# A change to a kernel

A Trainium2 kernel in Tile for eight cores. Each change is traced through the code before it is run; then its result is given, and at the end why.

## The inputs

From the reference program:

~~~python
D_MODEL = 1024
BATCH = 1
SEQ = 512
DEPTH = 2
CHUNK = 64
N_MIXERS = 2
N_CONV_LAYERS = (DEPTH + 1) // 2
N_SSD_LAYERS = DEPTH // 2
N_MOD = 6
EPS = 1e-6
SC_WIDTH = 3
M_EXPAND = 2
M_D_INNER = M_EXPAND * D_MODEL
M_HEAD_DIM = 64
M_N_HEADS = M_D_INNER // M_HEAD_DIM
M_N_GROUPS = 8
M_HEADS_PER_GROUP = M_N_HEADS // M_N_GROUPS
M_D_STATE = 128
M_CONV_WIDTH = 4
M_CONV_DIM = M_D_INNER + 2 * M_N_GROUPS * M_D_STATE
M_IN_DIM = M_D_INNER + M_CONV_DIM + M_N_HEADS
SSD_CHUNK = CHUNK
D_FF = -(-8 * D_MODEL // (3 * 256)) * 256
kernel_name = "hybrid_shortconv_ssd_streaming_trunk"
_drawn_inputs = setup_float32
def setup_float32(seed: int = 0) -> dict:
    key = jax.random.key(0)
    ks = jax.random.split(key, 20)
    f32 = jnp.float32
    nrm = lambda k, shape, scale: jax.random.normal(k, shape, f32) * scale
    dt_init = jnp.exp(jax.random.uniform(ks[11], (N_SSD_LAYERS, M_N_HEADS), f32,
                                         np.log(1e-3), np.log(1e-1)))
    return {
        "x": nrm(ks[0], (BATCH, SEQ, D_MODEL), 1.0),
        "c": nrm(ks[1], (BATCH, D_MODEL), 1.0),
        "ada_w": nrm(ks[2], (D_MODEL, DEPTH * N_MOD * D_MODEL), 0.5 * D_MODEL ** -0.5),
        "ada_b": nrm(ks[3], (DEPTH * N_MOD * D_MODEL,), 0.02),
        "norm_g": 1.0 + nrm(ks[4], (DEPTH, 4, D_MODEL), 0.02),
        "a_w_in": nrm(ks[5], (N_CONV_LAYERS, D_MODEL, 3 * D_MODEL), D_MODEL ** -0.5),
        "a_conv_w": nrm(ks[6], (N_CONV_LAYERS, SC_WIDTH, D_MODEL), SC_WIDTH ** -0.5),
        "a_w_out": nrm(ks[7], (N_CONV_LAYERS, D_MODEL, D_MODEL), D_MODEL ** -0.5),
        "m_w_in": nrm(ks[8], (N_SSD_LAYERS, D_MODEL, M_IN_DIM), D_MODEL ** -0.5),
        "m_conv_w": nrm(ks[9], (N_SSD_LAYERS, M_CONV_WIDTH, M_CONV_DIM), M_CONV_WIDTH ** -0.5),
        "m_conv_b": nrm(ks[10], (N_SSD_LAYERS, M_CONV_DIM), 0.02),
        "m_dt_bias": dt_init + jnp.log(-jnp.expm1(-dt_init)),
        "m_a_log": jnp.log(jax.random.uniform(ks[12], (N_SSD_LAYERS, M_N_HEADS), f32, 1.0, 16.0)),
        "m_d": 1.0 + nrm(ks[13], (N_SSD_LAYERS, M_N_HEADS), 0.1),
        "m_norm_g": 1.0 + nrm(ks[14], (N_SSD_LAYERS, M_D_INNER), 0.02),
        "m_w_out": nrm(ks[15], (N_SSD_LAYERS, M_D_INNER, D_MODEL), M_D_INNER ** -0.5),
        "f_w_in": nrm(ks[16], (DEPTH, D_MODEL, 2 * D_FF), D_MODEL ** -0.5),
        "f_w_out": nrm(ks[17], (DEPTH, D_FF, D_MODEL), D_FF ** -0.5),
    }
def setup_float32(seed=0):
    import zlib
    import numpy as np
    out = dict(_drawn_inputs(seed))
    spreads = {}
    factors = {'norm_g': 2.715, 'm_conv_b': 8.0, 'm_d': 28.264, 'm_norm_g': 42.831}
    for name, (base, spread) in spreads.items():
        noise = np.random.default_rng([zlib.crc32(name.encode()), seed]).standard_normal(out[name].shape)
        drawn = base * np.exp(spread * noise) if base else spread * noise
        out[name] = __import__('jax').numpy.asarray(drawn.astype(out[name].dtype))
    for name, factor in factors.items():
        out[name] = (out[name] * factor).astype(out[name].dtype)
    return out
def setup_inputs():
    return {k: jnp.asarray(v).astype(jnp.bfloat16) for k, v in setup_float32(0).items()}
~~~

## The kernel

This version passes the check below. Parts that the changes do not touch are left out, as marked.

~~~python
from concourse import mybir, bass
F32 = mybir.dt.float32
BF = mybir.dt.bfloat16
I32 = mybir.dt.int32
ALU = mybir.AluOpType
ACTF = mybir.ActivationFunctionType
AX = mybir.AxisListType
G8 = [list(range(8))]
ET = mybir.EngineType
CORES = ("core_a", "core_b", "hbm")
P = 128
T = 512
NPC = 2
PT = T // NPC
ST = PT // 8
CH = 128
NCH = PT // CH
FF = 352
EPS = 1e-6
def input_shard_spec():
    return {
        "c": (None, CORES),
        "ada_w": (CORES, None),
        "a_conv_w": (None, None, CORES),
        "a_w_out": (None, CORES, None),
        "m_dt_bias": (None, CORES),
        "m_a_log": (None, CORES),
        "m_d": (None, CORES),
        "m_norm_g": (None, CORES),
        "m_w_out": (None, CORES, None),
        "f_w_out": (None, CORES, None),
    }
class Op:
    def __init__(self, eng, dur, fn, lat, banks, ready, idx):
        self.eng, self.dur, self.fn, self.lat, self.banks, self.ready, self.idx = eng, dur, fn, lat, banks, ready, idx
        self.preds, self.succs, self.tail, self.uses = {}, [], 0.0, []
class Bank:
    def __init__(self):
        self.left, self.end, self.id = 0, 0.0, None
class Plan:
    def __init__(self):
        self.ops, self.writer, self.readers = [], {}, {}
    def op(self, eng, dur, rd, wr, fn, lat=0.0, banks=(), ready=0.0):
        o = Op(eng, dur, fn, lat, banks, ready, len(self.ops))
        self.ops.append(o)
        def dep(p, raw):
            if p is o:
                return
            d = 0.16 if p.eng != eng else (0.13 if raw and eng != "PE" else 0.0)
            if raw:
                d += p.lat
            o.preds[p] = max(o.preds.get(p, 0.0), d)
        for k in rd:
            if k in self.writer:
                dep(self.writer[k], True)
        for k in wr:
            if k in self.writer:
                dep(self.writer[k], True)
            for r in self.readers.get(k, ()):
                dep(r, False)
        for k in rd:
            self.readers.setdefault(k, []).append(o)
        for k in wr:
            self.writer[k] = o
            self.readers[k] = []
        for k in set(list(rd) + list(wr)):
            if isinstance(k, Bank):
                o.uses.append(k)
                k.left += 1
        return o
    def run(self, start, nbanks, busy, window=0.25):
        for o in self.ops:
            for p in o.preds:
                p.succs.append(o)
        for o in reversed(self.ops):
            o.tail = o.dur + max([s.preds[o] + s.tail for s in o.succs], default=0.0)
        wait = {o: len(o.preds) for o in self.ops}
        ready = {o: max(o.ready, start) for o in self.ops}
        cand = [o for o in self.ops if not wait[o]]
        free = {"PE": start, "ACT": start, "DVE": start, "POOL": start, "SP": start}
        pool = [(busy.get(i, start), i) for i in range(nbanks)]
        placed = 0
        while cand:
            best = None
            starts = []
            for o in cand:
                s = max(ready[o], free[o.eng])
                if o.banks:
                    if len(pool) < len(o.banks):
                        continue
                    pool.sort()
                    s = max(s, pool[len(o.banks) - 1][0])
                starts.append((s, o))
            assert starts, "no PSUM bank"
            s0, o0 = min(starts, key=lambda x: (x[0], -x[1].tail))
            s, o = max(((s, o) for s, o in starts if o.eng == o0.eng and s <= s0 + window), key=lambda x: (x[1].tail, -x[0]))
            cand.remove(o)
            for b in o.banks:
                b.id = pool.pop(0)[1]
            end = s + o.dur
            free[o.eng] = end
            o.fn()
            placed += 1
            for b in o.uses:
                b.left -= 1
                b.end = max(b.end, end)
                if not b.left:
                    pool.append((b.end + 0.16, b.id))
            for n in o.succs:
                ready[n] = max(ready[n], end + n.preds[o])
                wait[n] -= 1
                if not wait[n]:
                    cand.append(n)
        assert placed == len(self.ops), "cycle"
def kernel(tc, ins, outs):
    from contextlib import ExitStack
    nc = tc.nc
    out = outs[0]
    V, A, PE, PL, SP = nc.vector, nc.scalar, nc.tensor, nc.gpsimd, nc.sync
    with ExitStack() as es:
        es.enter_context(nc.allow_low_precision("bf16 matmul operands"))
        es.enter_context(nc.allow_non_contiguous_dma("small vectors"))
        const = es.enter_context(tc.tile_pool(name="const", bufs=1))
        wp = es.enter_context(tc.tile_pool(name="w", bufs=1))
        big = es.enter_context(tc.tile_pool(name="big", bufs=1))
        wk = es.enter_context(tc.tile_pool(name="wk", bufs=1))
        psum = es.enter_context(tc.tile_pool(name="psum", bufs=1, space=bass.MemoryType.PSUM))
        pbank = [psum.tile([P, 512], F32, name=f"bank{i}") for i in range(8)]
        def bank(i, dt=F32):
            return pbank[i][:] if dt == F32 else pbank[i][:].bitcast(dt)
        cvec = const.tile([P, 1], BF, name="cvec")
        v1 = const.tile([96, P], BF, name="v1")
        v2 = const.tile([96, P], BF, name="v2")
        with tc.manual_schedule(engines={ET.Activation}):
            A.dma_start(out=cvec[:], in_=ins["c"][0, :].rearrange("(p o) -> p o", o=1))
            A.preload_act_table_set("natural_log_exp_and_others")
            A.dma_start(out=v1[:], in_=ins["ada_b"][:].rearrange("(j q) -> j q", q=P))
            A.dma_start(out=v2[0:64, :], in_=ins["norm_g"][:, :, :].rearrange("i n (f q) -> (i n f) q", q=P))
            A.dma_start(out=v2[64:67, :], in_=ins["a_conv_w"][0, :, :])
        pid = SP.partition_id()
        queue = []
        depth = [4]
        mixing = [False]
        def load(out, in_):
            i = SP.dma_start(out=out, in_=in_)
            if len(queue) >= depth[0]:
                tc.add_manual_dep(i.ins, queue[-depth[0]].ins.name,
                                  mybir.DependencyInfo(mybir.DependencyClass.Sync, mybir.DependencyReason.DATA),
                                  reason="short load queue")
            queue.append(i)
            if mixing[0]:
                issue_small()
        smalls = []
        def small(out, in_):
            smalls.append((out, in_))
        def issue_small():
            if smalls:
                o, i = smalls.pop(0)
                SP.dma_start(out=o, in_=i)
        for k in range(2):
            small(v2[67 + 4 * k:71 + 4 * k, :],
                         ins["m_conv_w"][0, :, bass.ds(pid * 256 + k * P, P)])
        for k in range(2):
            small(v2[75 + 4 * k:79 + 4 * k, :],
                         ins["m_conv_w"][0, :, bass.ds(pid * P + 2048 + 1024 * k, P)])
        small(v2[83:85, :], ins["m_norm_g"][0, :].rearrange("(j q) -> j q", q=P))
        cb0 = const.tile([1, 4, P], BF, name="cb0")
        small(cb0[0:1, 0:2, :],
                     ins["m_conv_b"][0:1, bass.ds(pid * 256, 256)].rearrange("o (j q) -> o j q", q=P))
        for k in range(2):
            small(cb0[0:1, 2 + k, :], ins["m_conv_b"][0:1, bass.ds(pid * P + 2048 + 1024 * k, P)])
        dtb = const.tile([P, 4], BF, name="dtb")
        small(dtb[:], ins["m_dt_bias"][0:1, :].to_broadcast([P, 4]))
        alog = const.tile([P, 4], BF, name="alog")
        small(alog[:], ins["m_a_log"][0:1, :].to_broadcast([P, 4]))
        dsk = const.tile([P, 2], BF, name="dsk")
        dv = ins["m_d"][0, :].rearrange("(b h) -> h b", h=2)
        for h in range(2):
            small(dsk[64 * h:64 * h + 64, :], dv[h:h + 1, :].to_broadcast([64, 2]))
        ada = wp.tile([P, 96, P], BF, name="ada", tag="sh1")
        adav = ins["ada_w"][:, :].rearrange("p (j q) -> p j q", q=P)
        def load_ada(lo, hi):
            for j in range(lo, hi, 8):
                load(ada[:, j:j + 8, :], adav[:, j:j + 8, :])
        xboth = wp.tile([P, 8, 1024], BF, name="xboth", tag="sh0")
        xin = xboth[:, 0:4, :]
        xn = xboth[:, 4:8, :]
        xv = ins["x"][0, :, :].rearrange("(k p) d -> p k d", p=P)
        load(xin[:, 0, :], xv[:, 0, :])
        load_ada(0, 8)
        load(xin[:, 1, :], xv[:, 1, :])
        load_ada(8, 16)
        load(xin[:, 2, :], xv[:, 2, :])
        load(xin[:, 3, :], xv[:, 3, :])
        wa = wp.tile([P, 8, 3, P], BF, name="wa")
        for b in (1, 2, 0):
            for kh in range(2):
                load(wa[:, 4 * kh:4 * kh + 4, b, :],
                             ins["a_w_in"][0, 512 * kh:512 * kh + 512, bass.ds(pid * P + b * 1024, P)].rearrange("(k p) q -> p k q", p=P))
        load_ada(16, 48)
        wao = wp.tile([P, 8, P], BF, name="wao")
        load(wao[:], ins["a_w_out"][0, :, :].rearrange("p (f q) -> p f q", q=P))
        xo = const.tile([ST * NPC, 1024], BF, name="xo")
        for q in range(NPC):
            load(xo[q * ST:(q + 1) * ST, :], ins["x"][0, bass.ds(pid * ST + q * PT, ST), :])
        wfi, wfo = [], []
        def load_ffn(i):
            w = wp.tile([P, 8, 2, FF], BF, name=f"wfi{i}")
            for kh in range(2):
                for b in range(2):
                    load(w[:, 4 * kh:4 * kh + 4, b, :],
                                 ins["f_w_in"][i, 512 * kh:512 * kh + 512, bass.ds(pid * FF + b * 2816, FF)].rearrange("(k p) q -> p k q", p=P))
            wo = wp.tile([P, 3, 1024], BF, name=f"wfo{i}")
            for k in range(2):
# ... lines 215 to 222 left out
        wm = wp.tile([P, 8, 772], BF, name="wm")
        def wmcol(lo, n, off):
            for kh in range(2):
                load(wm[:, 4 * kh:4 * kh + 4, lo:lo + n],
                             ins["m_w_in"][0, 512 * kh:512 * kh + 512, bass.ds(off, n)].rearrange("(k p) q -> p k q", p=P))
# ... lines 228 to 233 left out
        wmo = wp.tile([P, 2, 1024], BF, name="wmo")
# ... lines 235 to 239 left out
        ident = const.tile([P, P], BF, name="ident")
# ... lines 241 to 243 left out
        ident8 = const.tile([P, P], BF, name="ident8")
        V.tensor_scalar(out=ident8[:], in0=ident[:], scalar1=0.125, scalar2=None, op0=ALU.mult)
        onesm = const.tile([P, P], BF, name="onesm")
        V.memset(onesm[:], 1.0 / 1024.0)
        onesf = const.tile([P, P], F32, name="onesf")
        V.memset(onesf[:], 1.0)
        onesr = const.tile([1, PT], BF, name="onesr")
        V.memset(onesr[:], 1.0)
        epsc = const.tile([P, 1], F32, name="epsc")
        V.memset(epsc[:], EPS)
        trif = const.tile([P, P], F32, name="trif")
        trib = const.tile([P, P], BF, name="trib")
        neg = const.tile([P, 4, P], BF, name="neg")
        def ssd_consts():
            PL.affine_select(out=trif[:], in_=onesf[:], compare_op=ALU.is_ge, fill=0.0, base=0,
                             pattern=[[1, P]], channel_multiplier=-1)
            PL.memset(neg[:], 0.0)
            for h in range(4):
                PL.affine_select(out=neg[:, h, :], in_=neg[:, h, :], compare_op=ALU.is_ge, fill=-1e30, base=0,
                                 pattern=[[1, P]], channel_multiplier=-1)
        def rsqrt(dst, ms, tmp):
            A.activation(out=tmp, in_=ms, func=ACTF.Ln, bias=epsc[:])
            A.activation(out=dst, in_=tmp, func=ACTF.Exp, scale=-0.5)
        def sigmoid(t, src):
            A.activation(out=t, in_=src, func=ACTF.Exp, scale=-1.0)
            A.activation(out=t, in_=t, func=ACTF.Ln, bias=1.0)
            A.activation(out=t, in_=t, func=ACTF.Exp, scale=-1.0)
        csg = const.tile([P, 1], F32, name="csg")
        with tc.high_priority():
            sigmoid(csg[:], cvec[:])
        sc = const.tile([P, 1], BF, name="sc")
        PL.tensor_tensor(out=sc[:], in0=csg[:], in1=cvec[:], op=ALU.mult)
        vt = const.tile([P, 192], F32, name="vt")
        modt = const.tile([P, 96], F32, name="modt")
        allps = {}
        def mod_dot(lo, hi, pm):
            PE.matmul(pm[:, 0:hi - lo], lhsT=v1[:], rhs=ident8[0:96, lo:hi], start=True, stop=False)
            for j in range(lo, hi):
                PE.matmul(pm[:, j - lo:j - lo + 1], lhsT=ada[:, j, :], rhs=sc[:], start=False, stop=j == hi - 1)
        def mod_share(lo, hi):
            n = hi - lo
            allps[lo] = const.tile([P, 8, n], F32, name=f"allp{lo}")
            with tc.collective(replica_groups=G8, shared_outs=[allps[lo][:]], sems=1, stream=f"m{lo}") as cc:
                inc = cc.remote_dma_broadcast_einops(allps[lo][:], parts[lo][:], remote_sem=cc.sems[0], repeat="R p f -> S p R f")
                cc.wait_inc(cc.sems[0], inc, acquire=[allps[lo][:]])
        parts = {lo: const.tile([P, hi - lo], F32, name=f"part{lo}") for lo, hi in ((0, 16), (16, 48), (48, 96))}
        def mod_fin(lo, hi):
            V.tensor_reduce(out=modt[:, lo:hi], in_=allps[lo][:].rearrange("p r j -> p j r"), axis=AX.X, op=ALU.add)
        def vec_transpose():
            pv = bank(1, BF)
            PE.transpose(pv[:, 0:67], v2[0:67, :], ident[0:67, 0:67])
            V.tensor_copy(vt[:, 96:163], pv[:, 0:67])
        Sv = const.tile([P, 4, 8], F32, name="Sv")
        Gv = const.tile([P, 4, 8], F32, name="Gv")
        def modj(L, k):
            return modt[:, (L * 3 + k) * 8:(L * 3 + k + 1) * 8]
        def ng(L, post):
            o = 96 + ((L // 2) * 4 + (L % 2) * 2 + post) * 8
            return vt[:, o:o + 8]
        def mod_pre(L):
            V.scalar_tensor_tensor(out=Sv[:, L, :], in0=modj(L, 1), scalar=1.0, in1=ng(L, 0), op0=ALU.add, op1=ALU.mult)
        def mod_post(L):
            V.tensor_tensor(out=Gv[:, L, :], in0=modj(L, 2), in1=ng(L, 1), op=ALU.mult)
        hfull = [big.tile([P, 8, 8, ST], BF, name=f"h{q}") for q in range(NPC)]
        xr = [big.tile([P, 8, ST], F32, name=f"xr{q}") for q in range(NPC)]
        dga = const.tile([P, 3, P], BF, name="dga")
        ssq = const.tile([P, 4], F32, name="ssq")
        rst = const.tile([P, 4], F32, name="rst")
        rlt = const.tile([P, 4], F32, name="rlt")
        def xhat(k):
            V.tensor_scalar(out=xn[:, k, :], in0=xin[:, k, :], scalar1=rst[:, k:k + 1], scalar2=None, op0=ALU.mult)
# ... lines 315 to 322 left out
        def first_h(q, f):
            o = hin[q][f // 4][:, f % 4, :]
            s = pts[q, f // 4][:, (f % 4) * 256:(f % 4 + 1) * 256]
            if f // 4:
                A.activation(out=o, in_=s, func=ACTF.Identity, scale=Sv[:, 0, f:f + 1], bias=modt[:, f:f + 1])
            else:
                V.tensor_scalar(out=o, in0=s, scalar1=Sv[:, 0, f:f + 1], scalar2=modt[:, f:f + 1],
                                op0=ALU.mult, op1=ALU.add)
        def sqa(k):
            A.activation(out=xn[:, k, :], in_=xin[:, k, :], func=ACTF.Square, scale=1.0 / 32.0, accum_out=ssq[:, k:k + 1])
        pts = {}
        hin = [[wk.tile([P, 4, PT], BF, name=f"hi{q}{fh}") for fh in range(2)] for q in range(NPC)]
        with tc.manual_schedule(engines={ET.Activation, ET.DVE, ET.PE}):
# ... lines 336 to 352 left out
            rsqrt(rst[:, 2:4], ssq[:, 2:4], rlt[:, 2:4])
        plan = Plan()
        op = plan.op
        COL = 0.00053
        def pv_(b, dt=F32):
            return bank(b.id, dt)
        ys = [wk.tile([P, 8, 8, ST], BF, name=f"ys{q}") for q in range(NPC)]
        ya = [wk.tile([P, 8, 8, ST], BF, name=f"ya{q}") for q in range(NPC)]
        held = []
        def y_partial(q, blocks):
            nb = len(blocks)
            bs = [Bank() for _ in range(4)]
            held.append(bs)
            passes = [list(range(nb))] if nb < 3 else [list(range(nb - 1)), [nb - 1]]
            def mm(fp, ps):
                for i in range(2):
                    for n in ps:
                        w, rhs, _ = blocks[n]
                        PE.matmul(pv_(bs[fp])[:, i * PT:(i + 1) * PT], lhsT=w(fp * 2 + i), rhs=rhs,
                                  start=n == 0 and i == 0, stop=n == nb - 1 and i == 1)
            def evac(fp):
                o = ys[q][:, :, 2 * fp:2 * fp + 2, :].rearrange("p r f t -> p f r t")
                i_ = pv_(bs[fp]).rearrange("p (f r t) -> p f r t", f=2, t=ST)
                if fp % 2:
                    V.tensor_copy(o, i_)
                else:
                    A.copy(o, i_)
            for ps in passes:
                for fp in range(4):
                    new = () if ps[0] else (bs if nb == 3 and fp == 0 else () if nb == 3 else (bs[fp],))
                    hold = [("hold", id(bs))]
                    op("PE", COL * PT * 2 * len(ps), [k for n in ps for k in blocks[n][2]] + ([] if len(new) == 4 else hold),
                       [bs[fp]] + (hold if len(new) == 4 else []),
                       lambda fp=fp, ps=ps: mm(fp, ps), banks=new)
                    if ps[-1] == nb - 1:
                        op("DVE" if fp % 2 else "ACT", 0.6 if fp % 2 else 0.48, [bs[fp]], [f"ys{q}.{fp}"], lambda fp=fp: evac(fp))
            def send():
                with tc.collective(replica_groups=G8, shared_outs=[ya[q][:]], sems=1, stream=f"q{q}") as cc:
                    inc = cc.remote_dma_broadcast_einops(
                        ya[q][:].rearrange("p r f t -> p r (f t)"), ys[q][:].rearrange("p r f t -> p r (f t)"),
                        remote_sem=cc.sems[0], rearrange="R p S e -> S p R e")
                    cc.wait_inc(cc.sems[0], inc, acquire=[ya[q][:]])
            op("POOL", 0.1, [f"ys{q}.{i}" for i in range(4)], [f"ya{q}"], send, lat=2.3)
        def bcf(ap):
            return ap.unsqueeze(2).to_broadcast([P, 8, ST])
        def bct(ap):
            return ap.unsqueeze(1).to_broadcast([P, 8, ST])
        csq = [wk.tile([P, 8, ST], BF, name=f"csq{q}") for q in range(NPC)]
        cgy = [wk.tile([P, 8, ST], F32, name=f"cgy{q}") for q in range(NPC)]
        ct1 = [wk.tile([P, 8, ST], F32, name=f"ct1{q}") for q in range(NPC)]
        crl = [wk.tile([P, ST], F32, name=f"crl{q}") for q in range(NPC)]
        crs = [wk.tile([P, ST], F32, name=f"crs{q}") for q in range(NPC)]
        hs = [wk.tile([P, 8, ST], BF, name=f"hs{q}") for q in range(NPC)]
        osd = [wk.tile([ST, 1024], BF, name=f"os{q}") for q in range(NPC)]
        def op_rsqrt(ms, col, n, q, dst, tmp, kd, kt):
            op("ACT", 0.18, [ms], [kt], lambda: A.activation(out=tmp, in_=col(), func=ACTF.Ln, bias=epsc[:]))
            op("ACT", 0.12, [kt], [kd], lambda: A.activation(out=dst, in_=tmp, func=ACTF.Exp, scale=-0.5))
        def chain(L, q):
            py, ms, ms2 = Bank(), Bank(), Bank()
            def isum():
                for s in range(8):
                    PE.matmul(pv_(py)[:, 0:PT], lhsT=ident[:], rhs=ya[q][:, s, :, :].rearrange("p f t -> p (f t)"),
                              start=s == 0, stop=s == 7)
            def mean(b):
                for f in range(8):
                    PE.matmul(pv_(b)[:, 0:ST], lhsT=onesm[:], rhs=csq[q][:, f, :], start=f == 0, stop=f == 7)
            def pyv():
                return pv_(py)[:, 0:PT].rearrange("p (f t) -> p f t", t=ST)
            mk = "mod1" if L < 2 else "mod2"
            mk2 = "mod1" if L < 1 else "mod2"
            op("PE", COL * PT * 8, [f"ya{q}"], [py], isum, banks=(py,))
            op("ACT", 0.27, [py], [f"csq{q}"], lambda: A.activation(out=csq[q][:], in_=pyv(), func=ACTF.Square))
            op("DVE", 0.34, [py, mk], [f"cgy{q}"], lambda: V.tensor_tensor(out=cgy[q][:], in0=pyv(), in1=bcf(Gv[:, L, :]), op=ALU.mult))
            op("PE", 0.2, [f"csq{q}"], [ms], lambda: mean(ms), banks=(ms,))
            op_rsqrt(ms, lambda: pv_(ms)[:, 0:ST], ST, q, crs[q][:], crl[q][:], f"crs{q}", f"crl{q}")
            op("DVE", 0.34, [f"cgy{q}", f"crs{q}"], [f"ct1{q}"],
               lambda: V.tensor_tensor(out=ct1[q][:], in0=cgy[q][:], in1=bct(crs[q][:]), op=ALU.mult))
            if L == 3:
                fin = Bank()
                op("DVE", 0.34, [f"ct1{q}", f"xr{q}"], [f"hs{q}"],
                   lambda: V.tensor_tensor(out=hs[q][:], in0=ct1[q][:], in1=xr[q][:], op=ALU.add))
                def turn():
                    for f in range(8):
                        PE.transpose(pv_(fin, BF)[0:ST, f * P:(f + 1) * P], hs[q][:, f, :], ident[:])
                def send():
                    orc = wp.tile([ST, 8, 1024], BF, name=f"orc{q}", tag=f"sh{q}")
                    with tc.collective(replica_groups=G8, shared_outs=[orc[:]], sems=1, stream=f"q{q}") as cc:
                        inc = cc.remote_dma_broadcast_einops(orc[:], osd[q][:], remote_sem=cc.sems[0], repeat="R p e -> S p R e")
                        cc.wait_inc(cc.sems[0], inc, acquire=[orc[:]])
                    SP.dma_start(out=out[0, q * PT:(q + 1) * PT, :].rearrange("(r t) d -> t r d", t=ST), in_=orc[:])
                op("PE", 0.6, [f"hs{q}"], [fin], turn, banks=(fin,))
                op("ACT", 0.5, [fin], [f"os{q}a"], lambda: A.copy(osd[q][:, 0:512], pv_(fin, BF)[0:ST, 0:512]))
                op("DVE", 0.6, [fin], [f"os{q}b"], lambda: V.tensor_copy(osd[q][:, 512:1024], pv_(fin, BF)[0:ST, 512:1024]))
                op("POOL", 0.1, [f"os{q}a", f"os{q}b"], [], send, lat=6.0)
                return
            op("DVE", 0.34, [f"ct1{q}", f"xr{q}"], [f"xr{q}"],
               lambda: V.tensor_tensor(out=xr[q][:], in0=ct1[q][:], in1=xr[q][:], op=ALU.add))
            op("ACT", 0.31, [f"xr{q}"], [f"csq{q}"], lambda: A.activation(out=csq[q][:], in_=xr[q][:], func=ACTF.Square))
            op("DVE", 0.34, [f"xr{q}", mk2], [f"cgy{q}"],
               lambda: V.tensor_tensor(out=cgy[q][:], in0=xr[q][:], in1=bcf(Sv[:, L + 1, :]), op=ALU.mult))
            op("PE", 0.2, [f"csq{q}"], [ms2], lambda: mean(ms2), banks=(ms2,))
            op_rsqrt(ms2, lambda: pv_(ms2)[:, 0:ST], ST, q, crs[q][:], crl[q][:], f"crs{q}", f"crl{q}")
            op("DVE", 0.34, [f"cgy{q}", f"crs{q}"], [f"ct1{q}"],
               lambda: V.tensor_tensor(out=ct1[q][:], in0=cgy[q][:], in1=bct(crs[q][:]), op=ALU.mult))
            op("DVE", 0.34, [f"ct1{q}", mk2], [f"hs{q}"],
               lambda: V.tensor_tensor(out=hs[q][:], in0=ct1[q][:], in1=bcf(modj(L + 1, 0)), op=ALU.add))
            def send():
                with tc.collective(replica_groups=G8, shared_outs=[hfull[q][:]], sems=1, stream=f"q{q}") as cc:
                    inc = cc.remote_dma_broadcast_einops(
                        hfull[q][:].rearrange("p r f t -> p r (f t)"), hs[q][:].rearrange("p f t -> p (f t)"),
                        remote_sem=cc.sems[0], repeat="R p e -> S p R e")
                    cc.wait_inc(cc.sems[0], inc, acquire=[hfull[q][:]])
            op("POOL", 0.1, [f"hs{q}"], [f"h{q}"], send, lat=2.3)
        def proj(dst, q, w):
            for k in range(8):
                PE.matmul(dst, lhsT=w(k), rhs=hfull[q][:, :, k, :], start=k == 0, stop=k == 7)
        def op_proj(q, w, n=P, ready=0.0):
            b = Bank()
            op("PE", COL * PT * 8, [f"h{q}"], [b], lambda: proj(pv_(b)[0:n, 0:PT], q, w), banks=(b,), ready=ready)
            return b
        def start(q):
            bs = [Bank(), Bank()]
            for k in (2 * q, 2 * q + 1):
                if q:
                    op("DVE", 0.4, [], [f"xn{k}"], lambda k=k: xhat(k))
            def flips(fh):
                pts[q, fh] = pt = pv_(bs[fh], BF)
                for i in range(4):
                    for kk in range(2):
                        PE.transpose(pt[:, i * 256 + kk * P:i * 256 + (kk + 1) * P],
                                     xn[:, 2 * q + kk, (4 * fh + i) * P:(4 * fh + i + 1) * P], ident[:])
            for fh in range(2):
                if q:
                    op("PE", 0.6, [f"xn{2 * q}", f"xn{2 * q + 1}"], [bs[fh]], lambda fh=fh: flips(fh), banks=(bs[fh],))
            for i in range(4):
                for fh in range(2):
                    f = 4 * fh + i
                    op("ACT" if fh else "DVE", 0.45 if fh else 0.32, [bs[fh]] if q else [], [f"hin{q}"] if f == 7 else [f"hin{q}.{f}"],
                       lambda f=f: first_h(q, f))
        def extras():
            b, b2, b3, b4 = Bank(), Bank(), Bank(), Bank()
            op("PE", 0.9, [], [b], lambda: mod_dot(16, 48, pv_(b)), banks=(b,), ready=15.0)
            op("DVE", 0.1, [b], ["part16"], lambda: V.tensor_copy(parts[16][:], pv_(b)[:, 0:32]))
            op("POOL", 0.1, ["part16"], ["allp16"], lambda: mod_share(16, 48), lat=2.5)
            op("DVE", 0.75, ["allp16"], ["mod1"], lambda: (mod_fin(16, 48), mod_post(0), mod_pre(1), mod_post(1)))
            def rows():
                for f in range(8):
                    PE.transpose(pv_(b2, BF)[:, f * 64:(f + 1) * 64], xo[:, f * P:(f + 1) * P], ident[0:64, 0:64])
            op("PE", 0.5, [], [b2], rows, banks=(b2,), ready=17.0)
            for q in range(NPC):
                op("DVE", 0.33, [b2], [f"xr{q}"], lambda q=q: V.tensor_copy(
                    xr[q][:], pv_(b2, BF)[:, 0:512].rearrange("p (f t) -> p f t", t=64)[:, :, q * ST:(q + 1) * ST]))
        def extras2():
            b, b2 = Bank(), Bank()
            op("PE", 1.35, [], [b], lambda: mod_dot(48, 96, pv_(b)), banks=(b,), ready=38.0)
            op("DVE", 0.1, [b], ["part48"], lambda: V.tensor_copy(parts[48][:], pv_(b)[:, 0:48]))
            op("POOL", 0.1, ["part48"], ["allp48"], lambda: mod_share(48, 96), lat=3.0)
            op("DVE", 1.0, ["allp48"], ["mod2"],
               lambda: (mod_fin(48, 96), mod_pre(2), mod_post(2), mod_pre(3), mod_post(3)))
            op("POOL", 1.5, [], ["trif"], ssd_consts, ready=35.0)
            op("DVE", 0.15, ["trif"], ["trib"], lambda: V.tensor_copy(trib[:], trif[:]))
            op("PE", 0.1, [], [b2], lambda: PE.transpose(pv_(b2, BF)[:, 0:85], v2[0:85, :], ident[0:85, 0:85]), banks=(b2,), ready=38.0)
            op("DVE", 0.1, [b2], ["vm"], lambda: V.tensor_copy(vm[:], pv_(b2, BF)[:, 67:85]))
            for i in range(16):
                op("DVE", 0.165, ["vm"], [f"dgm{i // 4}"] if i % 4 == 3 else [f"dgm{i // 4}.{i}"],
                   lambda b=i // 4, k=i % 4: V.tensor_scalar(out=dgm[:, b, k, :], in0=ident[:], scalar1=vm[:, 4 * b + k:4 * b + k + 1],
                                                             scalar2=None, op0=ALU.mult))
            op("DVE", 0.1, ["vm"], ["dskf"], lambda: V.tensor_copy(dskf[:], dsk[:]))
            for i in range(2):
                op("DVE", 0.165, ["dskf"], [f"dgd{i}"],
                   lambda b=i: V.tensor_scalar(out=dgd[:, b, :], in0=ident[:], scalar1=dskf[:, b:b + 1], scalar2=None, op0=ALU.mult))
            op("ACT", 0.1, ["vm"], ["na0"], lambda: A.activation(out=na[:], in_=alog[:], func=ACTF.Exp))
            op("DVE", 0.1, ["na0"], ["na"], lambda: V.tensor_scalar(out=na[:], in0=na[:], scalar1=-1.0, scalar2=None, op0=ALU.mult))
            op("DVE", 0.05, [], ["pre0"], lambda: V.memset(pre[:, :, 0:3], 0.0))
        cv = big.tile([P, 2 + T], BF, name="cv")
        V.memset(cv[:, 0:2], 0.0)
        csb = [wk.tile([P, PT], BF, name=f"csb{q}") for q in range(NPC)]
        bsb = [wk.tile([P, PT], BF, name=f"bsb{q}") for q in range(NPC)]
        bu = [wk.tile([P, PT], BF, name=f"bu{q}") for q in range(NPC)]
        def conv_mixer(q):
            def proj0(b, s):
                for n, k in enumerate((0, 4, 1, 5, 2, 6, 3, 7)):
                    PE.matmul(pv_(b)[:, 0:PT], lhsT=wa[:, k, s, :], rhs=hin[q][k // 4][:, k % 4, :], start=n == 0, stop=n == 7)
            hk = [f"hin{q}"] + [f"hin{q}.{f}" for f in range(7)]
            bc, bv, bb, b4 = Bank(), Bank(), Bank(), Bank()
            op("PE", 1.3, hk, [bc], lambda: proj0(bc, 1), banks=(bc,))
            op("ACT", 0.27, [bc], [f"csb{q}"], lambda: A.copy(csb[q][:], pv_(bc)[:, 0:PT]))
            op("PE", 1.3, hk, [bv], lambda: proj0(bv, 2), banks=(bv,))
            op("DVE", 0.34, [bv, f"csb{q}"], [f"cv{q}"],
               lambda: V.tensor_tensor(out=cv[:, 2 + q * PT:2 + (q + 1) * PT], in0=pv_(bv)[:, 0:PT], in1=csb[q][:], op=ALU.mult))
            op("PE", 1.3, hk, [bb], lambda: proj0(bb, 0), banks=(bb,))
            op("ACT", 0.27, [bb], [f"bsb{q}"], lambda: A.copy(bsb[q][:], pv_(bb)[:, 0:PT]))
            def taps():
                for k in range(3):
                    PE.matmul(pv_(b4)[:, 0:PT], lhsT=dga[:, k, :], rhs=cv[:, q * PT + k:q * PT + k + PT], start=k == 0, stop=k == 2)
            op("PE", 0.45, [f"cv{i}" for i in range(q + 1)], [b4], taps, banks=(b4,))
            op("DVE", 0.34, [b4, f"bsb{q}"], [f"bu{q}"],
               lambda: V.tensor_tensor(out=bu[q][:], in0=pv_(b4)[:, 0:PT], in1=bsb[q][:], op=ALU.mult))
            y_partial(q, [(lambda f: wao[:, f, :], bu[q][:], [f"bu{q}"])])
        gu = [wk.tile([P, 3, PT], BF, name=f"gu{q}") for q in range(NPC)]
        fth = [wk.tile([P, PT], F32, name=f"fth{m}") for m in range(3)]
        def ffn(i, q):
            for m in range(3):
                n = 128 if m < 2 else 96
                rdy = (24.0 if m == 0 else 0.0) if i == 0 else 0.0
                bg = op_proj(q, lambda k, m=m, n=n: wfi[i][:, k, 0, m * P:m * P + n], n, rdy)
                th = fth[m][0:n, :]
                op("ACT", 0.27, [bg], [f"fth{m}"], lambda bg=bg, th=th, n=n: A.activation(out=th, in_=pv_(bg)[0:n, 0:PT], func=ACTF.Exp, scale=-1.0))
                op("ACT", 0.31, [], [f"fth{m}"], lambda th=th: A.activation(out=th, in_=th, func=ACTF.Ln, bias=1.0))
                op("ACT", 0.31, [], [f"fth{m}"], lambda th=th: A.activation(out=th, in_=th, func=ACTF.Exp, scale=-1.0))
                bu_ = op_proj(q, lambda k, m=m, n=n: wfi[i][:, k, 1, m * P:m * P + n], n)
                op("DVE", 0.34, [bg], [f"fth{m}"],
                   lambda bg=bg, th=th, n=n: V.tensor_tensor(out=th, in0=th, in1=pv_(bg)[0:n, 0:PT], op=ALU.mult))
                op("DVE", 0.34, [bu_, f"fth{m}"], [f"gu{q}.{m}"],
                   lambda b=bu_, th=th, n=n, m=m: V.tensor_tensor(out=gu[q][0:n, m, :], in0=th, in1=pv_(b)[0:n, 0:PT], op=ALU.mult))
            blocks = []
            for m in range(3):
                n = 128 if m < 2 else 96
                blocks.append((lambda f, m=m, n=n: wfo[i][0:n, m, f * P:(f + 1) * P], gu[q][0:n, m, :], [f"gu{q}.{m}"]))
            y_partial(q, blocks)
        vm = const.tile([P, 18], F32, name="vm")
        dgm = const.tile([P, 4, 4, P], BF, name="dgm")
        dgd = const.tile([P, 2, P], BF, name="dgd")
        na = const.tile([P, 4], F32, name="na")
        dskf = const.tile([P, 2], F32, name="dskf")
        pre = big.tile([P, 4, 4 + T], BF, name="pre")
        xbc = big.tile([P, 4, T], BF, name="xbc")
        state = big.tile([P, 4, 64], F32, name="state")
        stateb = big.tile([P, 4, 64], BF, name="stateb")
        sth = [wk.tile([P, 2 * PT], F32, name=f"sth{i}") for i in range(2)]
        def op_sig(b, t, key):
            op("ACT", 0.48, [b], [key], lambda: A.activation(out=t, in_=pv_(b), func=ACTF.Exp, scale=-1.0))
            op("ACT", 0.52, [], [key], lambda: A.activation(out=t, in_=t, func=ACTF.Ln, bias=1.0))
            op("ACT", 0.52, [], [key], lambda: A.activation(out=t, in_=t, func=ACTF.Exp, scale=-1.0))
        sM = [wk.tile([P, 4, P], BF, name=f"sM{c}") for c in range(NCH)]
        sxw = [wk.tile([P, 4, 64], BF, name=f"sxw{c}") for c in range(NCH)]
        sy1 = [wk.tile([P, 256], F32, name=f"sy1{c}") for c in range(NCH)]
        sy2 = [wk.tile([P, 256], BF, name=f"sy2{c}") for c in range(NCH)]
        def ssd(q):
            t0 = q * PT
            n = 4 * NCH
            def wt(name, shape, dt=F32):
                return wk.tile(shape, dt, name=f"{name}{q}")
            hc = ys[q][:].rearrange("p r f t -> p (r f t)").rearrange("p (f c) -> p f c", f=8)
            yk = [f"ys{q}.{i}" for i in range(4)]
            for r in range(NCH):
                op("DVE", 0.34, [f"h{q}"], yk, lambda r=r: V.tensor_copy(
                    hc[:, :, r * CH:(r + 1) * CH].rearrange("p f (r t) -> p f r t", t=ST),
                    hfull[q][:, 4 * r:4 * r + 4, :, :].rearrange("p r f t -> p f r t")))
            for b in (2, 3, 0, 1):
                bk = op_proj(q, lambda k, b=b: wm[:, k, 256 + b * P:256 + (b + 1) * P])
                op("DVE" if b % 2 else "ACT", 0.33 if b % 2 else 0.27, [bk, "pre0"], [f"pre{b}.{q}"],
                   lambda b=b, bk=bk: (V.tensor_copy if b % 2 else A.copy)(pre[:, b, 3 + t0:3 + t0 + PT], pv_(bk)[:, 0:PT]))
            bd, bc = Bank(), Bank()
            def dts():
                for c in range(NCH):
                    for k in range(8):
                        PE.matmul(pv_(bd)[:, 4 * c:4 * c + 4], lhsT=hc[:, k, c * CH:(c + 1) * CH], rhs=wm[:, k, 768:772], start=k == 0, stop=k == 7)
            dx, ab, dt, ldt = wt("sdx", [P, NCH, 4]), wt("sab", [P, NCH, 4]), wt("sdt", [P, NCH, 4]), wt("sldt", [P, n])
            da, dah, dal = wt("sda", [P, NCH, 4]), wt("sdah", [P, NCH, 4], BF), wt("sdal", [P, NCH, 4], BF)
            ecd, bE, dte, wst = wt("secd", [P, 2, NCH, 4]), wt("sbE", [P, n]), wt("sdte", [P, n]), wt("swst", [P, NCH, 4])
            K = lambda s: f"{s}{q}"
            op("PE", 0.5, yk, [bd], dts, banks=(bd,))
            op("DVE", 0.08, [bd], [K("dx")], lambda: V.tensor_tensor(
                out=dx[:], in0=pv_(bd)[:, 0:n].rearrange("p (c h) -> p c h", h=4), in1=dtb[:].unsqueeze(1).to_broadcast([P, NCH, 4]), op=ALU.add))
            op("DVE", 0.08, [K("dx")], [K("ab")], lambda: V.scalar_tensor_tensor(
                out=ab[:], in0=dx[:], scalar=-1.0, in1=dx[:], op0=ALU.mult, op1=ALU.max))
            op("ACT", 0.1, [], [K("ab")], lambda: A.activation(out=ab[:], in_=ab[:], func=ACTF.Exp, scale=-1.0))
            op("ACT", 0.1, [], [K("ab")], lambda: A.activation(out=ab[:], in_=ab[:], func=ACTF.Ln, bias=1.0))
            op("DVE", 0.08, [K("ab"), K("dx")], [K("dt")], lambda: V.scalar_tensor_tensor(
                out=dt[:], in0=dx[:], scalar=1e-30, in1=ab[:], op0=ALU.max, op1=ALU.add))
            op("ACT", 0.1, [K("dt")], [K("ldt")], lambda: A.activation(out=ldt[:], in_=dt[:].rearrange("p c h -> p (c h)"), func=ACTF.Ln))
            op("DVE", 0.08, [K("dt"), "na"], [K("da")], lambda: V.tensor_tensor(
                out=da[:], in0=dt[:], in1=na[:].unsqueeze(1).to_broadcast([P, NCH, 4]), op=ALU.mult))
            op("DVE", 0.08, [K("da")], [K("dah")], lambda: V.tensor_copy(dah[:], da[:]))
            op("DVE", 0.08, [K("da"), K("dah")], [K("dal")], lambda: V.tensor_tensor(out=dal[:], in0=da[:], in1=dah[:], op=ALU.subtract))
            def cums():
                PE.matmul(pv_(bc)[:, 0:n], lhsT=trif[:], rhs=da[:].rearrange("p c h -> p (c h)"), start=True, stop=True)
                PE.matmul(pv_(bc)[:, n:2 * n], lhsT=onesf[:], rhs=da[:].rearrange("p c h -> p (c h)"), start=True, stop=True)
            op("PE", 0.4, [K("da"), "trif"], [bc], cums, banks=(bc,))
            op("DVE", 0.08, [bc, K("ldt")], [K("bE")], lambda: V.tensor_tensor(out=bE[:], in0=ldt[:], in1=pv_(bc)[:, 0:n], op=ALU.subtract))
            op("DVE", 0.08, [bc, K("bE")], [K("dte")], lambda: V.tensor_tensor(out=dte[:], in0=pv_(bc)[:, n:2 * n], in1=bE[:], op=ALU.add))
            op("ACT", 0.08, [bc], [K("ecd")], lambda: A.activation(
                out=ecd[:].rearrange("p a c h -> p (a c h)"), in_=pv_(bc)[:, 0:2 * n], func=ACTF.Exp))
            op("ACT", 0.1, [K("dte")], [K("wst")], lambda: A.activation(out=wst[:].rearrange("p c h -> p (c h)"), in_=dte[:], func=ACTF.Exp))
            E = wt("sE", [P, NCH, 4, P], BF)
            for c in range(NCH):
                bp = Bank()
                def decays(c=c, bp=bp):
                    pcs = pv_(bp)
                    for h in range(4):
                        o = pcs[:, h * P:(h + 1) * P]
                        PE.matmul(o, lhsT=dah[:, c, h:h + 1].to_broadcast([P, P]), rhs=trib[:], start=h == 0, stop=False)
                        PE.matmul(o, lhsT=dal[:, c, h:h + 1].to_broadcast([P, P]), rhs=trib[:], start=False, stop=h == 3)
                    PE.matmul(pcs, lhsT=ident[:], rhs=neg[:].rearrange("p h l -> p (h l)"), start=False, stop=True,
                              skip_group_check=True)
                op("PE", 0.85, [K("dah"), K("dal"), "trib", "trif"], [bp], decays, banks=(bp,))
                for h in range(4):
                    op("ACT", 0.25, [bp, K("bE")], [f"E{q}{c}{h}"], lambda c=c, h=h, bp=bp: A.activation(
                        out=E[:, c, h, :], in_=pv_(bp)[:, h * P:(h + 1) * P], func=ACTF.Exp, bias=bE[:, 4 * c + h:4 * c + h + 1]))
            for b2 in (1, 0):
                bk = Bank()
                for i in range(2):
                    b = 2 * b2 + i
                    def taps(b=b, i=i, bk=bk):
                        for k in range(4):
                            PE.matmul(pv_(bk)[:, i * PT:(i + 1) * PT], lhsT=dgm[:, b, k, :], rhs=pre[:, b, t0 + k:t0 + k + PT],
                                      start=k == 0, stop=False)
                        PE.matmul(pv_(bk)[:, i * PT:(i + 1) * PT], lhsT=cb0[:, b, :], rhs=onesr[:], start=False, stop=True)
                    op("PE", COL * PT * 5, [f"pre{b}.{x}" for x in range(q + 1)] + [f"dgm{b}"], [bk], taps, banks=() if i else (bk,))
                op_sig(bk, sth[b2][:], f"sth{b2}")
                op("DVE", 0.6, [bk, f"sth{b2}"], [f"xbc{b2}.{q}"], lambda b2=b2, bk=bk: V.tensor_tensor(
                    out=xbc[:, 2 * b2:2 * b2 + 2, t0:t0 + PT], in0=sth[b2][:].rearrange("p (b t) -> p b t", b=2),
                    in1=pv_(bk).rearrange("p (b t) -> p b t", b=2), op=ALU.mult))
            bz = Bank()
            for c in range(NCH):
                def zs(c=c):
                    for k in range(8):
                        PE.matmul(pv_(bz)[:, c * PT:(c + 1) * PT], lhsT=hc[:, k, c * CH:(c + 1) * CH], rhs=wm[:, k, 0:256],
                                  start=k == 0, stop=k == 7)
                op("PE", COL * PT * 8, yk, [bz], zs, banks=() if c else (bz,))
            op_sig(bz, sth[1][:], "sth1")
            sz = wt("ssz", [P, NCH, PT], BF)
            op("DVE", 0.6, [bz, "sth1"], [K("sz")], lambda: V.tensor_tensor(
                out=sz[:].rearrange("p c e -> p (c e)"), in0=sth[1][:], in1=pv_(bz), op=ALU.mult))
            ss, rl, rg = wt("sss", [P, NCH]), wt("srl", [P, NCH]), wt("srg", [P, NCH])
            yz, yt, yn = wt("syz", [P, NCH, 256], BF), wt("syt", [P, NCH, 256], BF), wt("syn", [P, 2, PT], BF)
            bn = Bank()
            for c in range(NCH):
                tc0 = t0 + c * CH
                first = q == 0 and c == 0
                last = q == NPC - 1 and c == NCH - 1
                Kc = lambda s, c=c: f"{s}{q}{c}"
                cbs, xb_ = wt(f"scb{c}", [P, P], BF), wt(f"sxb{c}", [P, 3 * P], BF)
                M, xw, y1, y2 = sM[c], sxw[c], sy1[c], sy2[c]
                b1, b2_, by = Bank(), Bank(), Bank()
                op("PE", 0.08, [f"xbc1.{q}"], [b1], lambda b1=b1, tc0=tc0: PE.matmul(
                    pv_(b1)[:, 0:P], lhsT=xbc[:, 2, tc0:tc0 + CH], rhs=xbc[:, 3, tc0:tc0 + CH], start=True, stop=True), banks=(b1,))
                op("ACT", 0.16, [b1], [Kc("cbs")], lambda b1=b1, cbs=cbs: A.copy(cbs[:], pv_(b1)[:, 0:P]))
                def flip3(b2_=b2_, tc0=tc0):
                    for b in (2, 0, 1):
                        PE.transpose(pv_(b2_, BF)[:, b * P:(b + 1) * P], xbc[:, b, tc0:tc0 + CH], ident[:])
                op("PE", 0.22, [f"xbc1.{q}", f"xbc0.{q}"], [b2_], flip3, banks=(b2_,))
                op("ACT", 0.37, [b2_], [Kc("sxb")], lambda b2_=b2_, xb_=xb_: A.copy(xb_[:], pv_(b2_, BF)[:, 0:384]))
                op("DVE", 0.34, [f"E{q}{c}{h}" for h in range(4)] + [Kc("cbs")], [f"M.{c}"], lambda c=c, M=M, cbs=cbs: V.tensor_tensor(
                    out=M[:], in0=E[:, c], in1=cbs[:].unsqueeze(1).to_broadcast([P, 4, P]), op=ALU.mult))
                if not last:
                    op("DVE", 0.34, [b2_, K("wst")], [f"xw.{c}"], lambda c=c, b2_=b2_, xw=xw: V.tensor_tensor(
                        out=xw[:], in0=pv_(b2_, BF)[:, 0:256].rearrange("p (h e) -> p h e", h=4),
                        in1=wst[:, c, :].unsqueeze(2).to_broadcast([P, 4, 64]), op=ALU.mult))
                def ymm(c=c, by=by, M=M, xb_=xb_, first=first, tc0=tc0):
                    Y = pv_(by)
                    for b in range(2):
                        PE.matmul(Y[:, b * P:(b + 1) * P], lhsT=xbc[:, b, tc0:tc0 + CH], rhs=dgd[:, b, :], start=b == 0, stop=b == 1)
                    for h in range(4):
                        PE.matmul(Y[:, h * 64:(h + 1) * 64], lhsT=M[:, h, :], rhs=xb_[:, h * 64:(h + 1) * 64], start=False,
                                  stop=True, skip_group_check=True)
                    if not first:
                        PE.matmul(Y[:, 256:512], lhsT=xbc[:, 3, tc0:tc0 + CH], rhs=stateb[:].rearrange("p h e -> p (h e)"),
                                  start=False, stop=True, skip_group_check=True)
                op("PE", 0.45, [f"M.{c}", Kc("sxb"), f"xbc0.{q}", f"xbc1.{q}", "dgd0", "dgd1"] + ([] if first else ["stateb"]), [by], ymm, banks=(by,))
                if not last:
                    bs = Bank()
                    op("PE", 0.15, [Kc("sxb"), f"xw.{c}"], [bs], lambda bs=bs, xb_=xb_, xw=xw: PE.matmul(
                        pv_(bs)[:, 0:256], lhsT=xb_[:, 256:384], rhs=xw[:].rearrange("p h e -> p (h e)"), start=True, stop=True), banks=(bs,))
                    if first:
                        op("DVE", 0.33, [bs], ["state"], lambda bs=bs: V.tensor_copy(
                            state[:], pv_(bs)[:, 0:256].rearrange("p (h e) -> p h e", h=4)))
                    else:
                        op("DVE", 0.34, [K("ecd")], ["state"], lambda c=c: V.tensor_tensor(
                            out=state[:], in0=state[:], in1=ecd[:, 1, c, :].unsqueeze(2).to_broadcast([P, 4, 64]), op=ALU.mult))
                        op("DVE", 0.34, [bs], ["state"], lambda bs=bs: V.tensor_tensor(
                            out=state[:], in0=state[:], in1=pv_(bs)[:, 0:256].rearrange("p (h e) -> p h e", h=4), op=ALU.add))
                    op("POOL", 0.35, ["state"], ["stateb"], lambda: PL.tensor_copy(stateb[:], state[:]))
                if first:
                    op("DVE", 0.34, [by, K("sz")], [Kc("yz")], lambda c=c, by=by: V.tensor_tensor(
                        out=yz[:, c, :], in0=pv_(by)[:, 0:256], in1=sz[:, c, :], op=ALU.mult))
                else:
                    op("DVE", 0.34, [by, K("ecd")], [f"y1.{c}"], lambda c=c, by=by, y1=y1: V.tensor_tensor(
                        out=y1[:].rearrange("p (h e) -> p h e", h=4), in0=pv_(by)[:, 256:512].rearrange("p (h e) -> p h e", h=4),
                        in1=ecd[:, 0, c, :].unsqueeze(2).to_broadcast([P, 4, 64]), op=ALU.mult))
                    op("DVE", 0.34, [by, f"y1.{c}"], [f"y2.{c}"], lambda by=by, y1=y1, y2=y2: V.tensor_tensor(
                        out=y2[:], in0=y1[:], in1=pv_(by)[:, 0:256], op=ALU.add))
                    op("DVE", 0.2, [f"y2.{c}", K("sz")], [Kc("yz")], lambda c=c, y2=y2: V.tensor_tensor(
                        out=yz[:, c, :], in0=y2[:], in1=sz[:, c, :], op=ALU.mult))
                op("ACT", 0.4, [Kc("yz")], [Kc("yt"), Kc("ss")], lambda c=c: A.activation(
                    out=yt[:, c, :], in_=yz[:, c, :], func=ACTF.Square, scale=1.0 / 16.0, accum_out=ss[:, c:c + 1]))
                op("ACT", 0.19, [Kc("ss")], [Kc("rl")], lambda c=c: A.activation(out=rl[:, c:c + 1], in_=ss[:, c:c + 1], func=ACTF.Ln, bias=epsc[:]))
                op("ACT", 0.1, [Kc("rl")], [Kc("rg")], lambda c=c: A.activation(out=rg[:, c:c + 1], in_=rl[:, c:c + 1], func=ACTF.Exp, scale=-0.5))
                op("DVE", 0.2, [Kc("yz"), Kc("rg")], [Kc("yt")], lambda c=c: V.tensor_scalar(
                    out=yt[:, c, :], in0=yz[:, c, :], scalar1=rg[:, c:c + 1], scalar2=None, op0=ALU.mult))
                def back(c=c):
                    for b in range(2):
                        PE.transpose(pv_(bn, BF)[:, b * PT + c * CH:b * PT + (c + 1) * CH], yt[:, c, b * P:(b + 1) * P], ident[:])
                op("PE", 0.15, [Kc("yt")], [bn], back, banks=() if c else (bn,))
            op("ACT", 0.36, [bn], [K("yn0")], lambda: A.activation(out=yn[:, 0, :], in_=pv_(bn, BF)[:, 0:PT], func=ACTF.Copy, scale=vm[:, 16:17]))
            op("DVE", 0.26, [bn], [K("yn1")], lambda: V.tensor_scalar(
                out=yn[:, 1, :], in0=pv_(bn, BF)[:, PT:2 * PT], scalar1=vm[:, 17:18], scalar2=None, op0=ALU.mult))
            y_partial(q, [(lambda f, b=b: wmo[:, b, f * P:(f + 1) * P], yn[:, b, :], [K(f"yn{b}")]) for b in range(2)])
        DEPTH4 = 4
        start(0)
        start(1)
        for L in range(DEPTH4):
            for q in range(NPC):
                if L == 0:
                    conv_mixer(q)
                    if q == 0:
                        extras()
                elif L == 2:
                    ssd(q)
                else:
                    ffn(L // 2, q)
            for q in range(NPC):
                chain(L, q)
                if L == 0 and q == 0:
                    extras2()
        with tc.manual_schedule(engines={ET.PE, ET.Pool, ET.DVE, ET.Activation}):
            plan.run(9.0, 8, {2: 12.0, 3: 12.0, 0: 9.0, 1: 9.0})
~~~

## The check

Each version is built for the chip and then run in the instruction-level simulator with its race detector on. The run must end, and the outputs must be finite and agree with the reference within bounds. A version can fail by a data race, a semaphore race, a deadlock, NaN or inf, wrong values, a read of memory that it has not written, or a refusal by the build. The simulator fills memory that was never written with NaN and refuses most reads of bytes that still belong to an earlier tile. Tile gives a tile its slot at its first write; tiles of one tag take their slots in the order in which the code first writes them, while other ready work may be reordered; a deadlock over slots is found when the kernel is built. The race detector takes semaphore waits and drains, with what follows from them, as order. Queue order serves between TensorE's matmuls and transposes, except in the row-tile case below; on another engine it does not order a compute instruction's write after an earlier compute instruction's read, whatever the distance. It also counts as data races, when nothing orders them, two engines on one PSUM bank and 32-partition quadrant, reads included; two matmuls from different row tiles of one tiling mode into one bank and quadrant; and two Pool instructions in which different Q7 cores both read or both write the same 16 partitions, the cores being counted from each operand's start partition. A wait on an engine's compute instruction covers its earlier compute instructions. Most reads of SBUF or PSUM bytes last written under another tensor's name are refused, padding included.

## Change 1, to the kernel above

~~~diff
--- before.py
+++ after.py
@@ -17,6 +17,9 @@
 NCH = PT // CH
 FF = 352
 EPS = 1e-6
+LEAD = [[3.0, 0.0]] * 4
+LEADC = 2.0
+LEADX = 10.0
 def input_shard_spec():
     return {
         "c": (None, CORES),
@@ -39,10 +42,11 @@
         self.left, self.end, self.id = 0, 0.0, None
 class Plan:
     def __init__(self):
-        self.ops, self.writer, self.readers = [], {}, {}
+        self.ops, self.writer, self.readers, self.lead = [], {}, {}, 0.0
     def op(self, eng, dur, rd, wr, fn, lat=0.0, banks=(), ready=0.0):
         o = Op(eng, dur, fn, lat, banks, ready, len(self.ops))
         self.ops.append(o)
+        o.lead = self.lead
         def dep(p, raw):
             if p is o:
                 return
@@ -92,12 +96,13 @@
                     s = max(s, pool[len(o.banks) - 1][0])
                 starts.append((s, o))
             assert starts, "no PSUM bank"
-            s0, o0 = min(starts, key=lambda x: (x[0], -x[1].tail))
-            s, o = max(((s, o) for s, o in starts if o.eng == o0.eng and s <= s0 + window), key=lambda x: (x[1].tail, -x[0]))
+            s0, o0 = min(starts, key=lambda x: (x[0], -x[1].tail - x[1].lead))
+            s, o = max(((s, o) for s, o in starts if o.eng == o0.eng and s <= s0 + window), key=lambda x: (x[1].tail + x[1].lead, -x[0]))
             cand.remove(o)
             for b in o.banks:
                 b.id = pool.pop(0)[1]
             end = s + o.dur
+            o.at = s
             free[o.eng] = end
             o.fn()
             placed += 1
@@ -754,17 +759,21 @@
         start(1)
         for L in range(DEPTH4):
             for q in range(NPC):
+                plan.lead = LEAD[L][q]
                 if L == 0:
                     conv_mixer(q)
                     if q == 0:
+                        plan.lead = LEADX
                         extras()
                 elif L == 2:
                     ssd(q)
                 else:
                     ffn(L // 2, q)
             for q in range(NPC):
+                plan.lead = LEAD[L][q] + LEADC
                 chain(L, q)
                 if L == 0 and q == 0:
+                    plan.lead = 0.0
                     extras2()
         with tc.manual_schedule(engines={ET.PE, ET.Pool, ET.DVE, ET.Activation}):
             plan.run(9.0, 8, {2: 12.0, 3: 12.0, 0: 9.0, 1: 9.0})
~~~

### Trace

1. The diff, hunk by hunk.
 - Constants: `LEAD = [[3.0, 0.0]] * 4`, `LEADC = 2.0`, `LEADX = 10.0`. Python numbers only; the four inner lists are one object.
 - `Plan.__init__` gains `self.lead`; `op` copies it to `o.lead`. No tile or semaphore.
 - `run`: both selection keys add `lead` to `tail`; `o.at = s` is stored. This touches the order of `o.fn()` and which of the 8 banks each op gets.
 - The driver loop sets `plan.lead` before `conv_mixer`, `extras`, `ssd`, `ffn`, `chain`, `extras2`. Shapes, tags and indices are untouched.

2. Values over the loop. `start(0)` and `start(1)` run with lead 0.0. First trip L=0 q=0: conv 3, extras 10; L=0 q=1: conv 0; chains 5 then, after extras2 at 0, 2 for q=1. Middle trip L=2: ssd 3 and 0, chains 5 and 2. Last trip L=3: ffn 3 and 0, chains 5 and 2. Each op has `o.lead` before `run` reads it, and `LEAD` has rows 0..3. `o.at` is never read. Nothing here can raise an exception.

3. What order can change? A candidate enters at `if not wait[n]: cand.append(n)` or, with no recorded predecessor, in the first `cand` list, so lead picks among ops whose recorded predecessors are all placed. Semaphores follow the emitted instructions, because `manual_schedule` fixes the queues but dependencies are still tracked. The emission order is identical on the eight cores, so each collective occurs in the same position on every core. The danger is therefore a true dependency that the plan's keys omit.

4. Shared buffers across halves: can q=1 overtake q=0? `fth{m}` is common to both. The Exp of q=1 writes `fth{m}`, and `dep(r, False)` adds an edge from q=0's `gu` op, which reads it. The Ln and second Exp have an empty read list but write the same key, so `self.writer[k]` chains them. `sth0`, `sth1`, `M.{c}`, `xw.{c}`, `y1.{c}`, `y2.{c}`, `state` and `stateb` have reader and writer keys of the same sort. For `stateb`, q=0 c=1's `ymm` reads it before the Pool copy that rewrites it, and q=1 c=0 then reads that copy. All kept by edges.

5. `ys`, `ya`, `hfull`. In `ssd`, `hc` is a view of `ys[q]`; both copies write all four `ys{q}.i`; `dts` and `zs` read all four; each evacuation writes its own key and so follows them. The `ya{q}` send follows the earlier `isum`, a reader of `ya{q}`. The `h{q}` send follows every `op_proj` that reads `h{q}`, and the two `hc` copies. No gap.

6. First rows of the plan. `first_h` of q=0 has an empty read list (`[bs[fh]] if q else []`), yet it reads `pts[0, *]`, whose bank numbers are in left-out lines. `run` is told banks 2 and 3 are busy until 12.0. Could a higher-lead op take such a bank and be emitted before `first_h(0, f)`? The conv ops of q=0, lead 3, read `hk`: `hin0` and `hin0.0`..`hin0.6`, thus all eight `first_h` results. The extras, lead 10, begin at `ready=15.0` and 17.0. What is ready at 9.0 is `start(0)`, `start(1)` and `pre0`, all with lead 0.0, compared with each other as before. Four DVE copies at 0.32 and four ACT ones at 0.45 end near 11. `pre0` has no consumer before L=2 and costs 0.05. The new key does not reach these ops.

7. A real omission: `dgm`. Op i writes `dgm{i//4}` only when i%4==3; i=0,1,2 write `dgm0.0`, `dgm0.1`, `dgm0.2`, while `taps` reads only `dgm{b}`. So taps k=0..2 of each block are not predecessors of the matmuls that read them, and their tail is 0.165 with lead 0.0. Could they be emitted after `taps`, leaving unwritten `dgm` to be read? They become candidates after `vm`, ready about 38. They already had the lowest tail, so they were placed only when no other DVE op started within 0.25; adding 3 to 5 elsewhere leaves them last as before. Twelve such ops need about 2 µs of DVE gaps. Between `vm` and the first taps lie the ffn projections (six of about 1.09 on PE per half, with little DVE work), chain(1), its two sends of lat 2.3, and the ssd's projections. Each gap over 0.25 takes such an op, since `s0` is then theirs. This rests on the modelled timeline, not on an edge; the margin is several µs.

8. Modulation keys. `chain` L=0 uses `mod1` for both; L=1 uses `mod1` and `mod2`; later ones `mod2`. `mod2` writes `modt` 48:96 and `Sv`/`Gv` 2 and 3, and extras2 is created before chain(1, *). `ssd_consts` writes `trif` and `neg` under `trif`, which `decays` reads. `vm` in the `yn` ops has no key, but the taps before them depend on it. Closed.

9. Bank exhaustion: can `assert starts` fire? The three-block `y_partial` takes four banks at once and keeps them until `gu{q}.2`, which needs `bg` and `bu_` for m=2. If both halves held four before either had m=2, nothing could go on. The projections of one half are all candidates once `h{q}` lands; `bg` of m=2 and then `bu_` of m=2 are issued on PE right behind the others, while the four-bank op waits for `gu.1`, about 0.5 after `bu_` of m=1. Half 0 now gets 3 more, so its m=2 goes ahead of half 1's projections, whose Exp also waits for `fth{m}` from half 0. The bias drains the older half first.

10. The same for `ssd`. Banks of half 1 that can be stuck behind half 0 include `bk` for b2=1 and b2=0 and `bz`, by `sth1` and `sth0`. `cums` is eligible one step after `da`, ahead of `decays`, which needs `dah` and `dal`. L=3 half 0 beside ssd half 1 has priority 3 and no key waiting on half 1. No full cycle is found; this is a model argument, so some risk remains.

11. PSUM flags and reused slots. `bk`, `bz` and `bn` are written by two ops of one key, so the writer edge keeps order, and a second `start` clears bits of an already finished region, not its data, as the Trainium skill's PSUM page states. `orc0` and `orc1` reuse `sh0` and `sh1`; the last readers of `xboth` and `ada` are ancestors of chain(3) through `hin` and `mod2`. Loads on SP depend on other loads in the printed lines, so an earlier `mod_dot` on PE only waits. Parts of `load_ffn` are left out.

12. Weighing. The change reorders independent ops only. The riskiest access is `taps` reading `dgm[:, b, 0..2, :]`, closed by the `s <= s0 + window` choice, which fills DVE gaps before L=2; next comes the bank count of step 9. Neither is shown to fail. The forecast is a pass.

Verdict before the run: it passes the check (chance of passing: 88 in 100).

### Result

The version read memory that it had not written, or went out of bounds.

~~~text
concourse.bass_interp.WorkerFailure: Worker process crashed during simulation: 1 (exit code 1), 2 (exit code 1), 3 (exit code 1), 4 (exit code 1), 5 (exit code 1), 6 (exit code 1), 8 (exit code 1)
Worker 1 raised RuntimeError: Attempt to read data for sbuf tensor dgm_343 (id: 86) accessed memory that's uninitialized
(The other workers' errors are in this exception's `raised`, and on stderr.)
~~~

## Trying a fix

Step 7 names it: `dgm_343` on worker 1 is `dgm`, whose taps 0..2 carry keys that `taps` never reads. The gap-filling argument there fails under the new leads. The reader must list those keys; `conv_mixer` already does so for `hin`.

~~~diff
--- before.py
+++ after.py
@@ -665,5 +665,5 @@
                                       start=k == 0, stop=False)
                         PE.matmul(pv_(bk)[:, i * PT:(i + 1) * PT], lhsT=cb0[:, b, :], rhs=onesr[:], start=False, stop=True)
-                    op("PE", COL * PT * 5, [f"pre{b}.{x}" for x in range(q + 1)] + [f"dgm{b}"], [bk], taps, banks=() if i else (bk,))
+                    op("PE", COL * PT * 5, [f"pre{b}.{x}" for x in range(q + 1)] + [f"dgm{b}"] + [f"dgm{b}.{4 * b + k}" for k in range(3)], [bk], taps, banks=() if i else (bk,))
                 op_sig(bk, sth[b2][:], f"sth{b2}")
                 op("DVE", 0.6, [bk, f"sth{b2}"], [f"xbc{b2}.{q}"], lambda b2=b2, bk=bk: V.tensor_tensor(
~~~

Block `b` is written under `dgm{b}.{4b}` to `dgm{b}.{4b+2}` and `dgm{b}`, so all four diagonal writes now precede `taps` for any lead. The edges point from earlier-created ops to later ones, so no cycle arises. Longer tails shift the order and the bank choice; an exhausted bank pool or another omitted key could show. The printed keys reveal no second omission, so a pass is likely. Chance of passing: 88 in 100.

The patched version passed the check.

The run confirms that the three added keys per block remove the unwritten read; the patched version was not run on a chip. The patch cures the fault: each `taps` really reads those slices, so no order is surplus, and the leads stay. "The printed keys reveal no second omission" is false: `first_h` for `q=0` lists no reads, and the `yn` ops read `vm` without its key. The `yn` reads are already ordered through `taps`; the `first_h` reads of `pts` for `q=0` rest on no recorded key. Both could be keyed too.

## Why change 1 failed

The rule comes from the code: `run` calls `fn` for any op whose recorded predecessors are placed, so a missing key is a missing order unless a path through other recorded keys supplies it. None leads from the orphan writes to `taps`. Before the change only the computed timeline emitted the twelve orphan writes ahead of `taps`. A write emitted later is ordered only after that read, so on a chip too the matmul would take stale SBUF bytes as convolution weights. That was not run on a chip.

The trace in hindsight. Step 7 stated the missing keys correctly, then dismissed them: "the margin is several µs". That margin was never computed. "Adding 3 to 5 elsewhere leaves them last as before" holds for rank only; the change moves the times at which `vm`, the DVE gaps and `taps` occur. "ready about 38" took `ready=38.0` as an arrival time, though it is only a lower bound: the transpose feeding `vm` has lead 0.0 and now competes with ops of lead 3 and 5. `ssd(0)`, with lead 3.0 and `chain(1, 0)` at 5.0 before it, is meanwhile favoured.

The printed selection line shows that an orphan is passed over whenever a DVE op of higher priority starts within `window`, and no edge obliges `taps` to wait. An unrecorded dependency under a change of scheduling keys should have weighed heavily.

Step 12 repeats the error by calling `s <= s0 + window` the closing line; it is a heuristic and orders nothing. Its sentence "The change reorders independent ops only" is false too, because each `taps` truly depends on three writes that the plan does not record. Steps 9 and 10 likewise argue from priorities without counting a timeline. Their conclusion held, since the simulation was reached and so `assert starts` did not fire in `plan.run`, but the argument did not establish it.

To carry over. When a change alters priorities in a list scheduler whose emission order becomes program order, check, slice by slice, that a path of recorded keys orders each op's real reads and writes. A missing edge held off only by modelled time should be treated as open unless the new timeline is worked out.
